# A change to a kernel

A Trainium2 kernel in raw Bass. Each change is traced through the code before it is run; then its result is given, and at the end why.

## The inputs

From the reference program:

~~~python
D_MODEL = 1024
BATCH = 1
SEQ = 512
DEPTH = 1
DEC_BATCH = 8
DEC_SEQ = 1
PAST_LEN = 4096
PAGE_SIZE = 128
RET_HEADS = 4
RET_DK = 128
RET_DV = 128
RET_WIDTH = RET_HEADS * RET_DV
SSD_HEADS = 8
SSD_HEAD_DIM = 64
SSD_WIDTH = SSD_HEADS * SSD_HEAD_DIM
SSD_GROUPS = 2
SSD_STATE = 128
CONV_WIDTH = 4
CONV_CH = SSD_WIDTH + 2 * SSD_GROUPS * SSD_STATE
MIX_WIDTH = RET_WIDTH + SSD_WIDTH
CHUNK = 128
MEM_TOKENS = 256
X_HEADS = 4
X_HEAD_DIM = D_MODEL // X_HEADS
D_FF = 2816
ROPE_BASE = 10000.0
EPS = 1e-6
Q_END = RET_HEADS * RET_DK
K_END = Q_END + RET_HEADS * RET_DK
V_END = K_END + RET_WIDTH
G_END = V_END + RET_WIDTH
Z_END = G_END + SSD_WIDTH
XBC_END = Z_END + CONV_CH
IN_PROJ_WIDTH = XBC_END + SSD_HEADS
kernel_name = 'hymba_retnet_ssd_macaron_memxattn_step'
~~~

The reference program's inputs, by name, type and shape:

~~~text
x_prompt: float32 [1, 512, 1024]
x_sample: float32 [8, 1, 1024]
mem_prompt: float32 [1, 256, 1024]
state_ret: float32 [1, 8, 4, 128, 128]
state_ssm: float32 [1, 8, 8, 64, 128]
state_conv: float32 [1, 8, 3, 1024]
cache_mem_k: float32 [1, 8, 256, 4, 256]
cache_mem_v: float32 [1, 8, 256, 4, 256]
ffn1_norm: float32 [1, 1024]
ffn1_w1: float32 [1, 1024, 2816]
ffn1_w3: float32 [1, 1024, 2816]
ffn1_w2: float32 [1, 2816, 1024]
mix_norm: float32 [1, 1024]
w_in: float32 [1, 1024, 3592]
ret_gn_gain: float32 [1, 512]
conv_w: float32 [1, 4, 1024]
conv_b: float32 [1, 1024]
dt_bias: float32 [1, 8]
A_log: float32 [1, 8]
D_skip: float32 [1, 8]
ssd_norm: float32 [1, 512]
w_out: float32 [1, 1024, 1024]
x_norm: float32 [1, 1024]
mem_norm: float32 [1, 1024]
w_xq: float32 [1, 1024, 1024]
w_xk: float32 [1, 1024, 1024]
w_xv: float32 [1, 1024, 1024]
w_xo: float32 [1, 1024, 1024]
ffn2_norm: float32 [1, 1024]
ffn2_w1: float32 [1, 1024, 2816]
ffn2_w3: float32 [1, 1024, 2816]
ffn2_w2: float32 [1, 2816, 1024]
final_norm: float32 [1024]
~~~

## The kernel

This version passes the check below. Parts that the changes do not touch are left out, as marked.

~~~python
from contextlib import ExitStack
import numpy as np
import concourse.bass as bass
from concourse import mybir
F32 = mybir.dt.float32
F32R = mybir.dt.float32r
ALU = mybir.AluOpType
ACT = mybir.ActivationFunctionType
AX_X = mybir.AxisListType.X
P = 128
D = 1024
DT = D // P
SEQ = 512
NS = 8
T = NS + SEQ
HT = T // 2
BANK = 512
# ... lines 18 to 20 left out
HR = 4
HS = 8
HP = 64
SG = 2
CH = 128
NCH = SEQ // CH
MEM = 256
MT = MEM // P
XH = 4
TAPS = 4
EPS = 1e-6
RK_SCALE = 128.0 ** -0.5
# ... lines 33 to 38 stand in the diff
LEAD = 3
RING = 4
RAW = 2
GAMMA = [float(np.exp(np.log1p(-np.exp2(np.float64(-5.0 - h))))) for h in range(HR)]
STAGE_LIST = [
# ... lines 44 to 57 left out
NORM_LIST = [("ffn1", 8, T), ("mix", 8, T), ("mem", 8, MEM), ("ssd", 5, T), ("x", 8, T), ("ffn2", 8, T),
             ("final", 8, T)]
SPLIT_LIST = [("ffn1", 8), ("mix", 8), ("mem", 8), ("ret", 4), ("ssd", 4), ("x", 8), ("ffn2", 8)]
# ... lines 61 to 78 left out
UNIT_COLS = [s.cols for s in STAGES.values() for _ in range(s.units)]
# ... lines 80 to 86 left out
def tables():
# ... lines 88 to 94 left out
    i = np.arange(CH)
    diff = i[None, :] - i[:, None]
    dmat = np.where(diff >= 0, np.exp(log_g[:, None, None] * np.maximum(diff, 0)), 0.0) * RK_SCALE
    q_dec = np.exp(log_g[:, None] * (i[None, :] + 1.0))
    k_dec = np.exp(log_g[None, :] * (CH - 1.0 - i[:, None])) * RK_SCALE
# ... lines 100 to 103 left out
    mask = np.where(diff >= 0, 0.0, NEG)
# ... lines 105 to 113 left out
def build(nc, A):
    ctx = ExitStack()
    with ctx:
        def sb(name, shape, dt=F32, stack=ctx):
            return stack.enter_context(nc.sbuf_tensor(name, shape, dt))
        def sem(name):
            return ctx.enter_context(nc.semaphore(name))
        ps = ctx.enter_context(nc.psum_tensor("ps", [P, 8 * BANK], F32))
        def bank(b, n=BANK, at=0, rows=P, row0=0):
            return ps[row0:row0 + rows, b * BANK + at:b * BANK + at + n]
        def half(b, x):
            return ps[:, (b + x) * BANK:(b + x) * BANK + HT]
        def tile_halves(b):
            return ps[:, b * BANK:(b + 2) * BANK].rearrange("p (a c) -> p a c", a=2)[:, :, 0:HT]
        def two(ap):
            return ap.rearrange("p (a c) -> p a c", a=2)
        def f32(ap):
            return ap.bitcast(F32)
        h = sb("h", [P, DT, T])
        x_hi = sb("x_hi", [P, DT, T], F32R)
        x_lo = sb("x_lo", [P, DT, T], F32R)
        w_raw = [sb(f"w_raw{i}", [P, KH * P]) for i in range(RAW)]
        w_hi_t = [sb(f"w_hi{i}", [P, KH * P], F32R) for i in range(RING)]
        w_lo_t = [sb(f"w_lo{i}", [P, KH * P], F32R) for i in range(RING)]
        gains = sb("gains", [P, 6 * DT + HR + HR])
        square = sb("square", [P, 2 * P + 8 + LOW])
        xf = sb("xf", [P, 2, T])
        sq = sb("sq", [P, 2, T])
        sq_sum = sb("sq_sum", [P, T])
        rstd = sb("rstd", [P, T])
        row_std = sb("row_std", [P, 2, TOKT + MT])
# ... lines 145 to 147 left out
        fold = square[:, 2 * P + 8:2 * P + 8 + LOW]
        GAIN0 = {"ffn1": 0, "mem": 8, "mix": 16, "x": 24, "ffn2": 32, "final": 40, "ret": 48, "ssd": 52}
# ... lines 150 to 152 left out
        gu_hi = sb("gu_hi", [P, FT, T], F32R, ffn)
        gu_lo = sb("gu_lo", [P, FT, T], F32R, ffn)
        ffn.close()
        mix = ExitStack()
        def region(name, cols, *groups):
            out = []
            for g in groups:
                part = ExitStack()
                out += [sb(n, shape, F32R if n.endswith("_hi") or n.endswith("_lo") else F32, part)
                        for n, shape in g]
                part.close()
            sb("hold_" + name, [P, cols], F32, mix)
# ... lines 165 to 172 left out
        g_t, ret_lo, pick_q_hi, qr_hi, att_0 = region("g", HT4, [("g_t", [P, HR, T])],
                                                             [("ret_lo", [P, HR, T])],
                                                             [("pick_q_hi", [LOW + NS, NS, P]),
                                                              ("qr_hi", [LOW + NS, 2 * P])],
                                                             [("att_0", [P, XH, SEQ])])
        z_t, ssd_lo, att_1 = region("z", HT4, [("z_t", [P, 4, T])], [("ssd_lo", [P, 4, T])],
                                    [("att_1", [P, XH, SEQ])])
        ret_s, c_ret, mem_t, mem_k, ob_lo = region("h", HT4,
                                            [("ret_s", [P, 2, HR * P]), ("c_ret", [P, 2 * HR * CH + HR])],
# ... lines 182 to 203 stand in the diff
        conv_w = small[:, 0:TAPS * 8].rearrange("p (t n) -> p t n", t=TAPS)
        conv_b, dt_bias, a_log, d_skip = small[:, 32:40], small[:, 40:48], small[:, 48:56], small[:, 56:60]
        conv_s = sb("conv_s", [P, TAPS, 8 * NS], F32, mix)
        conv_last = sb("conv_last", [P, 8, TAPS - 1], F32, mix)
        wdt = sb("wdt", [P, DT * HS], F32, mix)
        wdt_hi = sb("wdt_hi", [P, DT * HS], F32R, mix)
        wdt_lo = sb("wdt_lo", [P, DT * HS], F32R, mix)
        NDT = TOKT * HS
        dts = sb("dts", [P, 10, NDT], F32, mix)
        dt_x, dt_ab, dt_e, dt_u, dt_d, dt_m, dt_t, a_dt, dt_r, a_cum = (dts[:, i, :] for i in range(10))
        a_exp = sb("a_exp", [P, HS], F32, mix)
        decay = sb("decay", [P, 2, NCH * HS], F32, mix)
        att_s = sb("att_s", [P, 2, 3 * XH], F32, mix)
        att_c = sb("att_c", [P, 2, 4 * NS * 2], F32, mix)
        def chunk(c):
            return slice(NS + c * CH, NS + (c + 1) * CH)
# ... lines 220 to 229 left out
        y_rows = cb[0:NS, 0, NS:T]
        q_mask, c_mask = cb[:, 1, NS:NS + HR * NS * NS], cb[:, 1, NS + HR * NS * NS:NS + (HR + SG) * NS * NS]
# ... lines 232 to 234 left out
        pick_h = flat(x_hi)[0:LOW + HR, DT * MEM:DT * MEM + HR * P].rearrange("p (h c) -> p h c", h=HR)
        inv_parts = flat(x_lo)[0:LOW + HR, DT * MEM:DT * MEM + T]
        inv_hi, inv_lo = inv_parts[0:HR, :], inv_parts[LOW:LOW + HR, :]
        pick_r = flat(x_hi)[0:LOW + NS * XH, 0:NS * XH * P].rearrange("p (r c) -> p r c", r=NS * XH)
        sr = flat(x_lo)[0:LOW + NS * XH, 0:MEM]
        mix.close()
# ... lines 241 to 262 left out
        def unit_hi(v, j, cols):
            nc.scalar.wait_ge(w_loaded[j % RAW], w_load_count(v, j))
            nc.scalar.wait_ge(unit_done, v - RING + 1)
            nc.scalar.activation(w_hi_t[j][:, 0:cols], w_raw[j % RAW][:, 0:cols], ACT.Copy).then_inc(w_hi, 1)
# ... lines 267 to 270 left out
        def unit_lo(v, j, cols):
            nc.vector.wait_ge(w_hi, v + 1)
            nc.vector.tensor_tensor(w_lo_t[j][:, 0:cols], w_raw[j % RAW][:, 0:cols], f32(w_hi_t[j][:, 0:cols]),
                                    ALU.subtract).then_inc(w_lo, 1)
# ... lines 275 to 284 left out
        def split_first(v):
            nc.scalar.wait_ge(w_loaded[v % RAW], 16 * (v // RAW + 1))
            nc.scalar.activation(w_hi_t[v][:, 0:UNIT_COLS[v]], w_raw[v % RAW][:, 0:UNIT_COLS[v]],
                                 ACT.Copy).then_inc(w_hi, 1)
# ... lines 289 to 303 left out
        def tile_products(slot, blocks, b, operand, k0, first, last, width=T, ready=None, within=None):
# ... lines 305 to 318 left out
        def gemm(stage, operand, ready, ready0, per_tile=1, width=T, after=None, norm=None):
            blocks = stage.cols // P
# ... lines 321 to 349 left out
        def norm_square(name, n, source, i=None):
            w = NORM_COLS[name]
            nc.scalar.wait_ge(sq_added, SQ0[name] + n if i is None else i * 2 + (SQ0[name] + n))
            nc.scalar.activation(sq[:, n % 2, 0:w], source, ACT.Square).then_inc(sq_done, 1)
# ... lines 354 to 376 left out
        def norm_rows_act(name):
            root, _, n = row_parts(name)
# ... lines 379 to 395 left out
        def norm_rstd_act(name, b=4):
# ... lines 397 to 401 left out
            nc.scalar.activation(rstd[:, lead:w], bank(b, w - lead), ACT.Copy).then_inc(rstd_done, 1)
        def gained_hi(name, k, source, dest):
            nc.scalar.activation(dest, source, ACT.Copy, scale=gain(name, k)).then_inc(x_hi_done, 1)
        def gained_lo(name, k, source, hi, dest, count):
            nc.vector.wait_ge(x_hi_done, count)
            nc.vector.scalar_tensor_tensor(out=dest, in0=source, scalar=gain(name, k), in1=f32(hi), op0=ALU.mult,
                                           op1=ALU.subtract).then_inc(x_lo_done, 1)
# ... lines 409 to 416 left out
        def h_tile_act(name, n, i=None):
            k = n if i is None else i * 2 + n
            norm_square(name, n, h[:, k, :], i)
            if isinstance(k, int):
                nc.scalar.activation(x_hi[:, k, :], h[:, k, :], ACT.Copy, scale=gain(name, k)).then_inc(x_hi_done, 1)
            else:
                nc.scalar.activation(x_hi[:, k, :], h[:, k, :], ACT.Copy,
                                     scale=gains[:, bass.ds(k + GAIN0[name], 1)]).then_inc(x_hi_done, 1)
        def h_tile_dve(name, n, i=None):
# ... lines 426 to 428 left out
            nc.vector.scalar_tensor_tensor(out=x_lo[:, k, :], in0=h[:, k, :], scalar=g, in1=f32(x_hi[:, k, :]),
                                           op0=ALU.mult, op1=ALU.subtract).then_inc(x_lo_done, 1)
# ... lines 431 to 436 left out
        def ffn_act(up, down, norm, next_norm, f):
            up, down = STAGES[up], STAGES[down]
            norm_of_h_act(norm)
            def up_turn(i):
                for j in range(RING):
# ... lines 442 to 446 left out
                    else:
                        ahead(unit_hi, up, i, j)
                        nc.scalar.wait_ge(gu_done, i * 2 + (f * FT + jj + 1))
                        nc.scalar.activation(gu_hi[:, i * 2 + jj, :], xf[:, jj, :], ACT.Copy).then_inc(gu_hi_done, 1)
# ... lines 451 to 461 left out
        def ffn_dve(up, down, norm, next_norm, f):
            up, down = STAGES[up], STAGES[down]
            norm_of_h_dve(norm)
            def up_turn(i):
                for j in range(RING):
# ... lines 467 to 482 left out
                    nc.vector.tensor_tensor(gu_lo[:, i * 2 + jj, :], product, f32(gu_hi[:, i * 2 + jj, :]),
                                            ALU.subtract).then_inc(gu_lo_done, 1)
# ... lines 485 to 496 left out
            turns(nc.vector, down, down_turn)
        mix_loaded = sem("mix_loaded")
        pads_clear = sem("pads_clear")
        dt_w_hi = sem("dt_w_hi")
# ... lines 501 to 506 stand in the diff
        dt_raw = sem("dt_raw")
        dt_abs = sem("dt_abs")
        dt_exp = sem("dt_exp")
        dt_one = sem("dt_one")
# ... lines 511 to 536 left out
        ssd_sd_done = sem("ssd_sd_done")
# ... lines 538 to 540 left out
        ssd_s_done = sem("ssd_s_done")
        ssm_stored = sem("ssm_stored")
        mem_loaded = sem("mem_loaded")
        gates_done = sem("gates_done")
        RET_TABLES = 2 * HR * CH
        CDEC = [float(np.exp(np.log1p(-np.exp2(np.float64(-5.0 - i))) * CH)) for i in range(HR)]
# ... lines 547 to 557 left out
        def v4(ap, n=HR):
            return ap.rearrange("p (h c) -> p h c", h=n)
        def qk_dve():
# ... lines 561 to 564 left out
            for j in range(8):
# ... lines 566 to 572 left out
                for lo, hi in ((0, 64), (64, 0)):
                    src = ps[hi:hi + 64, b * BANK:(b + 2) * BANK].rearrange("p (a c) -> p a c", a=2)[:, :, 0:HT]
# ... lines 575 to 579 left out
                if j == 0:
                    ahead(unit_lo, W_QK, 0, 0)
                    nc.vector.wait_ge(dt_w_hi, 1)
                    nc.vector.tensor_tensor(wdt_lo[:, :], wdt[:, :], f32(wdt_hi[:, :]),
                                            ALU.subtract).then_inc(dt_w_lo, 1)
        def qk_act():
            nc.scalar.wait_ge(mix_loaded, 96)
            nc.scalar.activation(wdt_hi[:, :], wdt[:, :], ACT.Copy).then_inc(dt_w_hi, 1)
            for j in range(8):
                ahead(unit_hi, W_QK, j // RING, j % RING)
        def token_cols(t):
            return chunk(t) if t < NCH else slice(0, P)
        def v_pe():
            nc.tensor.wait_ge(dt_w_lo, 1)
            for k in range(DT):
                cut = slice(k * HS, (k + 1) * HS)
                for a in range(2):
                    cols = slice(a * HT, (a + 1) * HT)
                    mm = three(bank(6 + a, HT, rows=HS), wdt_hi[:, cut], wdt_lo[:, cut], x_hi[:, k, cols],
# ... lines 599 to 602 left out
            for j in range(4):
                nc.tensor.wait_ge(w_lo, W_V.u0 + j + 1)
                for t in range(TOKT):
                    for kk in range(2):
                        k = 2 * j + kk
                        x_h, x_l = x_hi[:, k, token_cols(t)], x_lo[:, k, token_cols(t)]
                        w_h, w_l = (w[j][:, kk * BANK:(kk + 1) * BANK] for w in (w_hi_t, w_lo_t))
# ... lines 610 to 615 left out
        def v_act():
            nc.scalar.activation(a_exp[:, :], a_log, ACT.Exp).then_inc(a_exp_done, 1)
            for j in range(4):
                ahead(unit_hi, W_V, 0, j)
                if j == 0:
                    nc.scalar.wait_ge(dt_first, 1)
                    nc.scalar.wait_ge(rot_done, 8)
                    nc.scalar.activation(two(xf[0:HS, 0, :]), tile_halves(6)[0:HS], ACT.Copy).then_inc(dt_copied, 1)
            nc.scalar.wait_ge(unit_done, W_V.u0 + 4)
            for t in range(NCH):
# ... lines 626 to 633 stand in the diff
            nc.scalar.activation(dt_u, dt_u, ACT.Ln).then_inc(dt_log, 1)
        def v_dve():
            for j in range(4):
                ahead(unit_lo, W_V, 0, j)
# ... lines 638 to 640 left out
            nc.vector.wait_ge(dt_raw, 1)
            do(nc.vector.tensor_tensor(heads(dt_x), heads(bank(5, NDT)),
                                       row_parts("mix")[1].unsqueeze(2).to_broadcast([P, TOKT, HS]), ALU.mult))
            do(nc.vector.tensor_tensor(heads(dt_x), heads(dt_x),
# ... lines 645 to 650 stand in the diff
            do(nc.vector.tensor_scalar(dt_m, dt_d, 0.0, None, ALU.is_equal))
            nc.vector.tensor_tensor(dt_d, dt_d, dt_m, ALU.add).then_inc(dt_one, 1)
            nc.vector.wait_ge(dt_one, 1)
            do(nc.vector.reciprocal(dt_t, dt_d))
# ... lines 655 to 660 left out
            nc.vector.scalar_tensor_tensor(out=heads(a_dt), in0=heads(dt_r), scalar=-1.0,
                                           in1=a_exp[:, :].unsqueeze(1).to_broadcast([P, TOKT, HS]),
                                           op0=ALU.mult, op1=ALU.mult).then_inc(dt_done, 1)
        def ret_a_pe(c):
            if c == 0:
                nc.tensor.wait_ge(rot_done, 8)
                nc.tensor.wait_ge(vs_done, 1)
# ... lines 668 to 670 left out
            for i in range(HR):
                nc.tensor.matmul(bank(4, CH, i * CH), k_t[:, i, chunk(c)], q_t[:, i, chunk(c)], start=True, stop=True)
                mm = nc.tensor.transpose(bank(5, P, i * P), k_t[:, i, chunk(c)], ident)
            mm.then_inc(ret_a, 1)
        def ret_b_pe(c):
# ... lines 676 to 679 left out
            for i in range(HR):
                cut = slice(i * P, (i + 1) * P)
                nc.tensor.matmul(bank(6, CH, i * CH), v_t[:, c, cut], ret_w[:, cut], start=True, stop=c == 0)
                if c:
                    nc.tensor.matmul(bank(6, CH, i * CH), ret_s[:, (c - 1) % 2, cut], ret_qd[:, cut],
# ... lines 685 to 689 left out
        def ret_a_dve(c):
# ... lines 691 to 693 left out
            nc.vector.tensor_tensor(ret_w[:, :], bank(4), c_ret[:, 0:HR * CH], ALU.mult)
            nc.vector.tensor_tensor(v4(ret_k[:, :]), v4(bank(5)),
                                    c_ret[:, RET_TABLES:RET_TABLES + HR].unsqueeze(2).to_broadcast([P, HR, P]),
                                    ALU.mult)
            nc.vector.tensor_tensor(v4(ret_qd[:, :]), q_t[:, :, chunk(c)], v4(c_ret[:, HR * CH:2 * HR * CH]),
# ... lines 699 to 710 left out
        def ret_b_act(c):
            nc.scalar.wait_ge(ret_b, c + 1)
            nc.scalar.activation(q_t[:, :, chunk(c)], v4(bank(6)), ACT.Copy).then_inc(ret_y, 1)
# ... lines 714 to 716 left out
            gemm(W_XBC, x_tiles, x_lo_done, SPLIT0["mix"], after=after)
        def xbc_act():
            nc.scalar.wait_ge(pads_clear, 1)
# ... lines 720 to 729 left out
        def xbc_dve():
            do = own_v.do
            nc.vector.wait_ge(pads_clear, 1)
# ... lines 733 to 762 left out
        def conv_s_dve():
# ... lines 764 to 770 left out
            nc.vector.tensor_tensor(total.rearrange("p (n b) -> p n b", b=NS),
                                    total.rearrange("p (n b) -> p n b", b=NS),
                                    conv_b.unsqueeze(2).to_broadcast([P, 8, NS]), ALU.add).then_inc(conv_s_sum, 1)
# ... lines 774 to 780 left out
        def cum_pe():
            nc.tensor.wait_ge(dt_done, 1)
            nc.tensor.wait_ge(ret_w_done, NCH)
# ... lines 784 to 786 left out
        def cum_dve():
# ... lines 788 to 792 left out
            nc.vector.tensor_tensor(decay[:, 0, :], bank(4, n, n), a_cum[:, 0:n], ALU.subtract).then_inc(cum_diff, 1)
        def cum_act():
            nc.scalar.wait_ge(cum_diff, 1)
            nc.scalar.activation(decay[:, :, :], decay[:, :, :], ACT.Exp).then_inc(decay_done, 1)
            nc.scalar.activation(dt_e[0:NS, 0:HS], a_dt[0:NS, NCH * HS:TOKT * HS], ACT.Exp).then_inc(a_s_exp, 1)
        def ssd_a_pe(c):
            if c == 0:
                nc.tensor.wait_ge(xc_done, 8)
                nc.tensor.wait_ge(cum_diff, 1)
                nc.tensor.wait_ge(ret_y, NCH)
                nc.tensor.wait_ge(ret_s_done, NCH)
# ... lines 804 to 857 left out
        def ssd_b_dve(c):
# ... lines 859 to 864 left out
            if c == 0:
                nc.vector.tensor_copy(ssd_s[:, :], bank(5)).then_inc(ssd_s_done, 1)
            else:
                nc.vector.wait_ge(ssd_sd_done, c)
                nc.vector.tensor_tensor(ssd_s[:, :], ssd_sd[:, :], bank(5), ALU.add).then_inc(ssd_s_done, 1)
        def ssd_a_act(c):
# ... lines 871 to 873 left out
            nc.scalar.activation(ssd_e[:, :], ps[:, 6 * BANK:8 * BANK], ACT.Exp).then_inc(ea_done, 1)
            nc.scalar.activation(b_tok[:, :], bank(5, SG * P), ACT.Copy).then_inc(b_tok_done, 1)
            nc.scalar.wait_ge(lmat_raw, c + 1)
            nc.scalar.activation(ssd_l[:, :], ssd_l[:, :], ACT.Exp).then_inc(lmat_done, 1)
        def ssd_pool(c):
# ... lines 879 to 888 left out
            nc.gpsimd.tensor_tensor(v4(xdd[:, :], HS), v4(xdt[:, :], HS),
                                    decay[:, 0, heads].unsqueeze(2).to_broadcast([P, HS, HP]),
                                    ALU.mult).then_inc(xdd_done, 1)
            if c:
                nc.gpsimd.wait_ge(ssd_s_done, c)
                nc.gpsimd.tensor_tensor(v4(ssd_sd[:, :], HS), v4(ssd_s[:, :], HS),
                                        decay[:, 1, heads].unsqueeze(2).to_broadcast([P, HS, HP]),
                                        ALU.mult).then_inc(ssd_sd_done, 1)
            if c + 1 < NCH:
                au_pool(c + 1)
        def au_pool(c):
            if c == 0:
                nc.gpsimd.wait_ge(dt_done, 1)
                nc.gpsimd.wait_ge(ret_b, NCH)
            else:
                nc.gpsimd.wait_ge(ssd_a, c)
            nc.gpsimd.tensor_tensor(v4(ssd_au[:, :], HS), upper.unsqueeze(1).to_broadcast([P, HS, CH]),
                                    a_dt[:, c * HS:(c + 1) * HS].unsqueeze(2).to_broadcast([P, HS, CH]),
                                    ALU.mult).then_inc(au_done, 1)
        def gz_pe():
# ... lines 909 to 911 left out
            gemm(W_GZ, x_tiles, x_lo_done, SPLIT0["mix"], after=after)
# ... lines 913 to 942 left out
                    if j < 7:
                        ssd_b_dve(j // 2)
        def mem_square(n):
            if n == 0:
# ... lines 947 to 953 stand in the diff
        decb_raw = sem("decb_raw")
        decb_done = sem("decb_done")
        block_done = sem("block_done")
        state_loaded = [sem(f"state_loaded{i}") for i in range(3)]
# ... lines 958 to 961 left out
        state_stored = [sem(f"state_stored{i}") for i in range(3)]
# ... lines 963 to 979 left out
        def smp_rows_pe():
            nc.tensor.wait_ge(ssd_y, NCH)
            nc.tensor.wait_ge(ssd_s_done, NCH)
            nc.tensor.wait_ge(rstd_done, NORM_AT["mem"] + 1)
            for i in range(HR):
                nc.tensor.transpose(bank(4, P, i * P, rows=NS), k_t[:, i, 0:NS], ident)
                nc.tensor.transpose(bank(5, P, i * P, rows=NS), cx[:, i, 0:NS], ident)
            for g in range(SG):
                mm = nc.tensor.transpose(bank(6, P, g * P, rows=NS), cb[:, g, 0:NS], ident)
            mm.then_inc(smp_rows, 1)
        def decb_pe():
            nc.tensor.wait_ge(dm_done, 1)
            nc.tensor.wait_ge(lmat_raw, NCH)
# ... lines 993 to 1024 stand in the diff
                                                     op0=ALU.mult, op1=ALU.add)
            else:
                nc.vector.wait_ge(state_decayed, p - HR + 1)
                ins = nc.vector.tensor_tensor(piece, piece, outer, ALU.add)
            ins.then_inc(state_done, 1)
        def y_pe(p):
# ... lines 1031 to 1036 left out
            if p < HR:
                n, w, out = NS, P, bank(7, P, p * P, rows=NS)
                mask = [q_mask[:, (p * NS + b) * NS:(p * NS + b + 1) * NS] for b in range(NS)]
            else:
                g, q = (p - HR) // 2, (p - HR) % 2
# ... lines 1042 to 1048 stand in the diff
            nc.vector.wait_ge(smp_loaded, 16)
            nc.vector.wait_ge(xc_done, 9)
            nc.vector.wait_ge(rot_done, 8)
            column = own_column.rearrange("p (a b) -> p a b", a=NS).unsqueeze(1)
            for out, source, n in ((q_mask, q_t[:, :, 0:NS], HR), (c_mask, cb[:, SG:2 * SG, 0:NS], SG)):
                ins = nc.vector.tensor_tensor(out.rearrange("p (h a b) -> p h a b", h=n, a=NS),
                                              source.unsqueeze(3).to_broadcast([P, n, NS, NS]),
                                              column.to_broadcast([P, n, NS, NS]), ALU.mult)
            ins.then_inc(masks_done, 1)
        def y_rows_act(n):
# ... lines 1059 to 1061 left out
            nc.scalar.activation(y_rows, bank(7, rows=NS), ACT.Copy).then_inc(y_rows_done, 1)
        def y_back_pe(n):
# ... lines 1064 to 1068 left out
            for i in range(4):
                mm = nc.tensor.transpose(bank(6, NS, i * NS), y_rows[:, i * P:(i + 1) * P], ident[0:NS, 0:NS])
            mm.then_inc(y_back, 1)
        def rs_r_act():
            nc.scalar.wait_ge(y_back, 1)
            nc.scalar.wait_ge(masks_done, 1)
            nc.scalar.activation(q_t[:, :, 0:NS], v4(bank(6, HR * NS)), ACT.Copy).then_inc(rs_r, 1)
# ... lines 1076 to 1081 left out
        eye_s = ident[0:NS, 0:NS]
        def spread_ones(out, rows, n):
            return nc.gpsimd.tensor_tensor(out, fold[0:rows, 0:n].unsqueeze(2).to_broadcast([rows, n, P]),
                                           ones[0:rows, :].unsqueeze(1).to_broadcast([rows, n, P]), ALU.mult)
        def smp_pool():
            def block(p):
# ... lines 1088 to 1100 stand in the diff
                g, q = (p - HR) // 2, (p - HR) % 2
                return A[ssd][g][:, q * PIECE:(q + 1) * PIECE]
            def load(p):
# ... lines 1104 to 1116 stand in the diff
                nc.gpsimd.tensor_tensor(piece, piece,
                                        decb[:, :].rearrange("p (b h) -> p b h", b=NS)[:, 4 * q:4 * q + 4,
                                                                                       4 * g:4 * g + 4]
                                        .unsqueeze(3).to_broadcast([P, 4, 4, HP]), ALU.mult).then_inc(state_decayed, 1)
            nc.gpsimd.wait_ge(vs_done, 1)
            nc.gpsimd.wait_ge(ssd_b, NCH)
            nc.gpsimd.wait_ge(a_s_exp, 1)
            nc.gpsimd.tensor_tensor(dm[:, :].rearrange("p (b h) -> p b h", b=NS),
                                    dt_e[0:NS, 0:HS].unsqueeze(1).to_broadcast([NS, NS, HS]),
# ... lines 1126 to 1137 stand in the diff
            for p in range(PIECES):
                store(p)
                if p + 2 < PIECES:
                    block(p + 2)
                    if p + 2 >= HR:
                        decay(p + 2)
                if p + 3 < PIECES:
                    load(p + 3)
            nc.gpsimd.dma_start(A["o_conv_p"], conv_last[:, :, :]).then_inc(ssm_stored, 16)
# ... lines 1147 to 1153 stand in the diff
        def gn_act(i):
            nc.scalar.wait_ge(gn_centred, i + 1)
            nc.scalar.activation(q_t[:, i, NS:T], bank(6), ACT.Copy)
            nc.scalar.activation(gn_s[:, i, NS:T], bank(6), ACT.Square).then_inc(gn_squared, 1)
# ... lines 1158 to 1160 left out
        def gn_s_act():
            nc.scalar.wait_ge(gn_centred, HR + 1)
            nc.scalar.activation(q_t[:, :, 0:NS], v4(bank(6, HR * NS)), ACT.Copy)
            nc.scalar.activation(gn_s[:, :, 0:NS], v4(bank(6, HR * NS)), ACT.Square).then_inc(gn_squared, 1)
# ... lines 1165 to 1172 left out
        def gn_var_pe(n):
            nc.tensor.wait_ge(gn_squared, HR + n)
            w = GN_COLS[n].stop - GN_COLS[n].start
            for i in range(HR):
                mm = nc.tensor.matmul(bank(6, w, rows=HR), pick_mean[:, i * HR:(i + 1) * HR], gn_s[:, i, GN_COLS[n]],
                                      start=i == 0, stop=i == HR - 1)
            mm.then_inc(gn_var, 1)
        def gn_std_act(n):
            w = GN_COLS[n].stop - GN_COLS[n].start
            nc.scalar.wait_ge(gn_var, n + 1)
            nc.scalar.activation(GN_INV[n], bank(6, w, rows=HR), ACT.Sqrt, bias=eps[0:HR, :]).then_inc(gn_std, 1)
# ... lines 1184 to 1186 left out
        def gn_hi_act(n):
# ... lines 1188 to 1190 left out
            nc.scalar.activation(inv_hi[:, GN_COLS[n]], GN_INV[n], ACT.Copy).then_inc(gn_inv_hi, 1)
        def gn_lo_dve(n):
            nc.vector.wait_ge(gn_inv_hi, n + 1)
            nc.vector.tensor_tensor(inv_lo[:, GN_COLS[n]], GN_INV[n], f32(inv_hi[:, GN_COLS[n]]),
                                    ALU.subtract).then_inc(gn_inv_lo, 1)
# ... lines 1196 to 1214 left out
        def ret_hi_act(i):
# ... lines 1216 to 1219 left out
            nc.scalar.activation(ret_hi[:, i, :], xf[:, i % 2, :], ACT.Copy).then_inc(x_hi_done, 1)
        def ret_lo_dve(i):
            nc.vector.wait_ge(x_hi_done, SPLIT0["ret"] + i + 1)
            nc.vector.tensor_tensor(ret_lo[:, i, :], xf[:, i % 2, :], f32(ret_hi[:, i, :]),
                                    ALU.subtract).then_inc(x_lo_done, 1)
        def gated_dve(n):
            if n == 0:
                nc.vector.wait_ge(gates_done, 8)
                nc.vector.wait_ge(ssd_y, NCH)
# ... lines 1229 to 1256 left out
        def ssd_hi_act(k):
            nc.scalar.wait_ge(xf_done, MADE0["ssd"] + k + 1)
            nc.scalar.activation(ssd_hi[:, k, :], xf[:, k % 2, :], ACT.Copy).then_inc(x_hi_done, 1)
        def ssd_lo_dve(k):
            nc.vector.wait_ge(x_hi_done, SPLIT0["ssd"] + k + 1)
            nc.vector.tensor_tensor(ssd_lo[:, k, :], xf[:, k % 2, :], f32(ssd_hi[:, k, :]),
                                    ALU.subtract).then_inc(x_lo_done, 1)
# ... lines 1264 to 1341 left out
        def mem_v_act(mt):
            nc.scalar.wait_ge(unit_done, W_XV.u0 + 8)
            nc.scalar.activation(mem_v[:, mt, :], ps[:, 2 * mt * BANK:(2 * mt + 2) * BANK],
                                 ACT.Copy, scale=row_parts("mem")[1][:, mt:mt + 1]).then_inc(pair_free[mt], 1)
# ... lines 1346 to 1433 left out
        def q_rows_act(i):
# ... lines 1435 to 1439 left out
            nc.scalar.activation(qr_hi[0:NS, :], bank(4, MEM, rows=NS), ACT.Copy).then_inc(qr_hi_done, 1)
        def q_rows_dve(i):
            nc.vector.wait_ge(qr_hi_done, i + 1)
            nc.vector.tensor_tensor(qr_hi[LOW:LOW + NS, :], bank(4, MEM, rows=NS), f32(qr_hi[0:NS, :]),
                                    ALU.subtract).then_inc(qr_lo_done, 1)
# ... lines 1445 to 1485 left out
        def picks_pool():
            nc.gpsimd.wait_ge(unit_done, W_OUT.u0 + 8)
            nc.gpsimd.memset(f32(qr_hi[:, :]), 0.0).then_inc(picks_made, 1)
            spread_ones(pick_q_hi[:, :, :], LOW + NS, NS).then_inc(picks_made, 1)
        def pick_rows_pool():
            nc.gpsimd.wait_ge(unit_done, W_XQ.u0 + 8)
            spread_ones(pick_r, LOW + NROW, NROW).then_inc(picks_made, 1)
# ... lines 1493 to 1556 left out
        def o_pe(n):
            i, b = n // 2, O_BANKS[n % 4]
            if n == 0:
                nc.tensor.wait_ge(at_done, NCH)
# ... lines 1561 to 1566 left out
        def o_act(n):
            nc.scalar.wait_ge(o_done, n + 1)
            nc.scalar.activation(o_tiles(n)[0][:, NS:T], bank(O_BANKS[n % 4]), ACT.Copy).then_inc(o_hi, 1)
        def o_dve(n):
            nc.vector.wait_ge(o_hi, n + 1)
            hi, lo = o_tiles(n)
            nc.vector.tensor_tensor(lo[:, NS:T], bank(O_BANKS[n % 4]), f32(hi[:, NS:T]), ALU.subtract).then_inc(o_lo, 1)
        def cache_pool():
            picks_pool()
            for i in range(3):
                nc.gpsimd.wait_ge(state_stored[i], 16 * len(range(i, PIECES, 3)))
# ... lines 1578 to 1600 left out
        def s_probs_act():
            nc.scalar.wait_ge(spr_done, 1)
            nc.scalar.wait_ge(unit_done, W_XQ.u0 + 8)
            nc.scalar.activation(sr[0:NROW, :], s_rows[:, :], ACT.Copy).then_inc(sr_hi_done, 1)
        def s_lo_dve():
            nc.vector.wait_ge(sr_hi_done, 1)
            nc.vector.tensor_tensor(sr[LOW:LOW + NROW, :], s_rows[:, :], f32(sr[0:NROW, :]), ALU.subtract).then_inc(sr_lo_done, 1)
        def s_spread_pe(b):
# ... lines 1609 to 1611 left out
            elif b == 1:
                nc.tensor.wait_ge(ex_done, NCH)
# ... lines 1614 to 1713 left out
        def _(sp):
# ... lines 1715 to 1735 left out
        def _(act):
# ... lines 1737 to 1765 left out
        def _(dve):
# ... lines 1767 to 1773 left out
            ffn_dve("up1", "down1", "ffn1", "mix", 0)
            norm_of_h_dve("mix")
# ... lines 1776 to 1789 left out
        def _(pe):
            ffn_pe("up1", "down1", "ffn1", 0)
            gemm(W_QK, x_tiles, x_lo_done, SPLIT0["mix"], norm="mix")
# ... lines 1793 to 1804 left out
        def _(pool):
            norm_clear(pool)
            for n in range(DT):
                norm_add("ffn1", n, eng=pool)
            pool.wait_ge(unit_done, U_MIX)
            for dst, src in ((rope[:, :, :], "c_rope"), (c_ret[:, :], "c_ret"), (triangle[:, :], "c_triangle"),
# ... lines 1811 to 1816 stand in the diff
            pool.wait_ge(ret_stored, 16)
            pool.dma_start(mem_t[:, :, :], A["memT"]).then_inc(mem_loaded, 16)
            for c in range(NCH):
                ssd_pool(c)
# ... lines 1821 to 1829 left out
            pool.wait_ge(ssm_stored, 48)
            for i in range(3):
                pool.wait_ge(state_stored[i], 16 * len(range(i, PIECES, 3)))
# ... lines 1833 to 1840 left out
def lay_out(i):
# ... lines 1842 to 1859 left out
    a["small"] = cat([i["conv_w"][0].reshape(TAPS, 8, P).transpose(2, 0, 1).reshape(P, TAPS * 8),
                      columns(i["conv_b"][0]), np.broadcast_to(i["dt_bias"][0], (P, HS)),
                      np.broadcast_to(i["A_log"][0], (P, HS)),
                      columns(np.repeat(i["D_skip"][0], HP))], 1)
# ... lines 1864 to 1868 left out
    a["st_ret"] = i["state_ret"][0].transpose(1, 2, 0, 3).reshape(HR, P, NS * P)
    a["st_ssm"] = i["state_ssm"][0].reshape(NS, SG, 4, HP, P).transpose(1, 4, 0, 2, 3).reshape(SG, P, -1)
# ... lines 1871 to 1874 left out
OUTS = {"o_y": (P, DT, T), "o_ret_p": (P, HR * P), "o_ssm_p": (P, HS * HP), "o_conv_p": (P, 8, TAPS - 1),
        "o_conv_s": (P, TAPS - 1, 8 * NS), "o_ret_s": (HR, P, NS * P), "o_ssm_s": (SG, P, NS * 4 * HP),
# ... lines 1877 to 1900 left out
~~~

## The check

Each version is built for the chip and then run in the instruction-level simulator with its race detector on. The run must end, and the outputs must be finite and agree with the reference within bounds. A version can fail by a data race, a semaphore race, a deadlock, NaN or inf, wrong values, a read of memory that it has not written, or a refusal by the build. The simulator fills memory that was never written with NaN and refuses most reads of bytes that still belong to an earlier tile.

## Change 1, to the kernel above

~~~diff
--- before.py
+++ after.py
@@ -33,6 +33,7 @@
 X_SCALE = 256.0 ** -0.5
 NEG = -1.0e30
 LOW = 32
+R3 = 2 * LOW + NS
 PIECE = NS * P
 PIECES = 8
 TOKT = 5
@@ -182,22 +183,22 @@
                                             [("mem_t", [P, 8, MEM])], [("mem_k", [P, 8, MEM])],
                                             [("ob_lo", [P, 4, T])])
         (v_t, ret_w, ret_k, ret_qd, rope, conv_in,
-         b_tok, ssd_s, ssd_sd, ssd_au, ssd_l, ssd_e, xdt, xdd,
-         ks, xdts, bs, dm, decb, blocks, state,
+         ssd_au, ssd_l, ssd_e, xdt, xdd, b_tok, ssd_sd, ssd_s,
+         ks_hi, xdts_hi, bs_hi, dm, decb, blocks_hi, state,
          ret_hi,
          cache, s_rows, s_stat, y_out) = region("scratch", 6528,
                          [("v_t", [P, NCH, HR * P]), ("ret_w", [P, HR * CH]), ("ret_k", [P, HR * P]),
                           ("ret_qd", [P, HR * CH]), ("rope", [P, 2, T]), ("conv_in", [P, 2, SEQ + TAPS - 1])],
-                         [("b_tok", [P, SG * P]), ("ssd_s", [P, HS * HP]), ("ssd_sd", [P, HS * HP]),
-                          ("ssd_au", [P, HS * CH]), ("ssd_l", [P, HS * CH]), ("ssd_e", [P, HS * CH]),
-                          ("xdt", [P, HS * HP]), ("xdd", [P, HS * HP])],
-                         [("ks", [NS, HR * P]), ("xdts", [NS, HS * HP]), ("bs", [NS, SG * P]),
-                          ("dm", [NS, NS * HS]), ("decb", [P, NS * HS]), ("blocks", [NS, 2, PIECE]),
+                         [("ssd_au", [P, HS * CH]), ("ssd_l", [P, HS * CH]), ("ssd_e", [P, HS * CH]),
+                          ("xdt", [P, HS * HP]), ("xdd", [P, HS * HP]), ("b_tok", [P, SG * P]),
+                          ("ssd_sd", [P, HS * HP]), ("ssd_s", [P, HS * HP])],
+                         [("ks_hi", [R3, HR * P]), ("xdts_hi", [R3, HS * HP]), ("bs_hi", [R3, SG * P]),
+                          ("dm", [NS, NS * HS]), ("decb", [P, NS * HS]), ("blocks_hi", [R3, 2, PIECE]),
                           ("state", [P, 3, PIECE])],
                          [("ret_hi", [P, HR, T])],
                          [("cache", [P, 3, 2048]), ("s_rows", [NS * XH, MEM]), ("s_stat", [NS * XH, 4])],
                          [("y_out", [P, DT, T])])
-        vs = sb("vs", [NS, HR * P], F32, mix)
+        vs = sb("vs", [R3, HR * P], F32R, mix)
         triangle = sb("triangle", [P, 3 * P], F32, mix)
         centre, upper, mask = (triangle[:, i * P:(i + 1) * P] for i in range(3))
         small = sb("small", [P, TAPS * 8 + 8 + 8 + 8 + 4], F32, mix)
@@ -501,6 +502,7 @@
         dt_w_lo = sem("dt_w_lo")
         dve_step = sem("dve_step")
         rot_done = sem("rot_done")
+        vs_hi_done = sem("vs_hi_done")
         vs_done = sem("vs_done")
         dt_first = sem("dt_first")
         dt_copied = sem("dt_copied")
@@ -626,8 +628,11 @@
                 ins = nc.scalar.activation(v_t[:, t, :], bank(t), ACT.Copy, scale=row_std[:, 1, t:t + 1])
                 if t % 2:
                     ins.then_inc(pair_free[t // 2], 1)
-            nc.scalar.activation(vs[:, :], bank(4, rows=NS), ACT.Copy,
-                                 scale=row_std[0:NS, 1, NCH:NCH + 1]).then_inc(vs_done, 1)
+            nc.scalar.wait_ge(pads_clear, 2)
+            for r in (0, 2 * LOW):
+                ins = nc.scalar.activation(vs[r:r + NS, :], bank(4, rows=NS), ACT.Copy,
+                                           scale=row_std[0:NS, 1, NCH:NCH + 1])
+            ins.then_inc(vs_hi_done, 1)
             nc.scalar.wait_ge(dt_abs, 1)
             nc.scalar.activation(dt_e, dt_ab, ACT.Exp, scale=-1.0).then_inc(dt_exp, 1)
             nc.scalar.wait_ge(dt_one, 1)
@@ -645,6 +650,10 @@
                                        dt_bias.unsqueeze(1).to_broadcast([P, TOKT, HS]), ALU.add))
             nc.vector.scalar_tensor_tensor(out=dt_ab, in0=dt_x, scalar=-1.0, in1=dt_x, op0=ALU.mult,
                                            op1=ALU.max).then_inc(dt_abs, 1)
+            nc.vector.wait_ge(vs_hi_done, 1)
+            nc.vector.scalar_tensor_tensor(out=vs[LOW:LOW + NS, :], in0=bank(4, rows=NS),
+                                           scalar=row_std[0:NS, 1, NCH:NCH + 1], in1=f32(vs[0:NS, :]), op0=ALU.mult,
+                                           op1=ALU.subtract).then_inc(vs_done, 1)
             nc.vector.wait_ge(dt_exp, 1)
             do(nc.vector.tensor_scalar(dt_u, dt_e, 1.0, None, ALU.add))
             do(nc.vector.tensor_scalar(dt_d, dt_u, -1.0, None, ALU.add))
@@ -947,7 +956,9 @@
                 nc.scalar.wait_ge(mem_loaded, 16)
             norm_square("mem", n, mem_t[:, n, :])
         smp_rows = sem("smp_rows")
+        smp_clear = sem("smp_clear")
         ks_done = sem("ks_done")
+        smp_lo_done = sem("smp_lo_done")
         xdts_done = sem("xdts_done")
         a_s_exp = sem("a_s_exp")
         dm_done = sem("dm_done")
@@ -993,32 +1004,42 @@
             nc.tensor.matmul(bank(7, NS * HS, 128), ones[0:NS, :], dm[:, :], start=True, stop=True).then_inc(decb_raw, 1)
         def smp_rows_act():
             nc.scalar.wait_ge(smp_rows, 1)
-            nc.scalar.wait_ge(ssm_stored, 16)
-            nc.scalar.activation(ks[:, :], bank(4, rows=NS), ACT.Copy, scale=RK_SCALE)
-            nc.scalar.activation(bs[:, :], bank(6, SG * P, rows=NS), ACT.Copy).then_inc(ks_done, 1)
+            nc.scalar.wait_ge(smp_clear, 3)
+            for r in (0, LOW):
+                nc.scalar.activation(ks_hi[r:r + NS, :], bank(4, rows=NS), ACT.Copy, scale=RK_SCALE)
+                nc.scalar.activation(bs_hi[r:r + NS, :], bank(6, SG * P, rows=NS), ACT.Copy).then_inc(ks_done, 1)
+            nc.scalar.wait_ge(xdts_done, 1)
+            for r in (0, 2 * LOW):
+                ins = nc.scalar.activation(xdts_hi[r:r + NS, :], y_rows, ACT.Copy)
+            ins.then_inc(ks_done, 1)
             nc.scalar.wait_ge(decb_raw, 1)
             nc.scalar.activation(decb[:, :], bank(7, NS * HS, 128), ACT.Copy).then_inc(decb_done, 1)
         def smp_rows_dve():
             nc.vector.wait_ge(smp_rows, 1)
-            nc.vector.wait_ge(ssm_stored, 16)
-            nc.vector.tensor_tensor(v4(xdts[:, :], HS), v4(bank(5, rows=NS), HS),
+            nc.vector.tensor_tensor(v4(y_rows, HS), v4(bank(5, rows=NS), HS),
                                     dt_r[0:NS, NCH * HS:TOKT * HS].unsqueeze(2).to_broadcast([NS, HS, HP]),
                                     ALU.mult).then_inc(xdts_done, 1)
+            nc.vector.wait_ge(ks_done, 3)
+            nc.vector.scalar_tensor_tensor(out=ks_hi[2 * LOW:R3, :], in0=bank(4, rows=NS), scalar=RK_SCALE,
+                                           in1=f32(ks_hi[0:NS, :]), op0=ALU.mult, op1=ALU.subtract)
+            nc.vector.tensor_tensor(bs_hi[2 * LOW:R3, :], bank(6, SG * P, rows=NS), f32(bs_hi[0:NS, :]), ALU.subtract)
+            nc.vector.tensor_tensor(xdts_hi[LOW:LOW + NS, :], y_rows, f32(xdts_hi[0:NS, :]),
+                                    ALU.subtract).then_inc(smp_lo_done, 1)
+        BUFFER = (0, 2, 1)
         def outer_pe(p):
             if p == 0:
-                nc.tensor.wait_ge(ks_done, 1)
-                nc.tensor.wait_ge(xdts_done, 1)
+                nc.tensor.wait_ge(smp_lo_done, 1)
             else:
                 nc.tensor.wait_ge(state_done, p)
             nc.tensor.wait_ge(block_done, p + 1)
-            rows = ks[:, p * P:(p + 1) * P] if p < HR else bs[:, (p - HR) // 2 * P:((p - HR) // 2 + 1) * P]
+            rows = ks_hi[:, p * P:(p + 1) * P] if p < HR else bs_hi[:, (p - HR) // 2 * P:((p - HR) // 2 + 1) * P]
             for a in range(2):
-                mm = nc.tensor.matmul(bank(4 + a), rows, blocks[:, p % 2, a * BANK:(a + 1) * BANK],
+                mm = nc.tensor.matmul(bank(4 + a), rows, blocks_hi[:, p % 2, a * BANK:(a + 1) * BANK],
                                       start=True, stop=True)
             mm.then_inc(outer_done, 1)
         def state_dve(p):
             nc.vector.wait_ge(outer_done, p + 1)
-            outer, piece = ps[:, 4 * BANK:4 * BANK + PIECE], state[:, p % 3, :]
+            outer, piece = ps[:, 4 * BANK:4 * BANK + PIECE], state[:, BUFFER[p % 3], :]
             if p < HR:
                 nc.vector.wait_ge(state_loaded[p % 3], 16 * (p // 3 + 1))
                 ins = nc.vector.scalar_tensor_tensor(out=piece, in0=piece, scalar=GAMMA[p], in1=outer,
@@ -1042,7 +1063,7 @@
                 n, w, out = NS // 2, 4 * HP, bank(7, 4 * HP, g * 4 * HP, rows=NS)
                 mask = [c_mask[:, (g * NS + 4 * q + b) * NS:(g * NS + 4 * q + b + 1) * NS] for b in range(4)]
             for b in range(n):
-                mm = nc.tensor.matmul(out, mask[b], state[:, p % 3, b * w:(b + 1) * w],
+                mm = nc.tensor.matmul(out, mask[b], state[:, BUFFER[p % 3], b * w:(b + 1) * w],
                                       start=b == 0 and (p < HR or q == 0), stop=b == n - 1 and (p < HR or q == 1))
             mm.then_inc(y_done, 1)
         def masks_dve():
@@ -1088,13 +1109,13 @@
                 if p >= 2:
                     nc.gpsimd.wait_ge(outer_done, p - 1)
                 if p < HR:
-                    n, w, source, own = NS, P, vs[:, p * P:(p + 1) * P], eye_s
+                    n, w, source, own = NS, P, vs[:, p * P:(p + 1) * P], fold[0:R3, 0:NS]
                 else:
                     g, q = (p - HR) // 2, (p - HR) % 2
-                    n, w, source, own = 4, 4 * HP, xdts[:, g * 4 * HP:(g + 1) * 4 * HP], eye_s[:, 4 * q:4 * q + 4]
-                nc.gpsimd.tensor_tensor(blocks[:, p % 2, :].rearrange("p (b c) -> p b c", b=n),
-                                        source.unsqueeze(1).to_broadcast([NS, n, w]),
-                                        own.unsqueeze(2).to_broadcast([NS, n, w]), ALU.mult).then_inc(block_done, 1)
+                    n, w, source, own = 4, 4 * HP, xdts_hi[:, g * 4 * HP:(g + 1) * 4 * HP], fold[0:R3, 4 * q:4 * q + 4]
+                nc.gpsimd.tensor_tensor(blocks_hi[:, p % 2, :].rearrange("p (b c) -> p b c", b=n),
+                                        f32(source).unsqueeze(1).to_broadcast([R3, n, w]),
+                                        own.unsqueeze(2).to_broadcast([R3, n, w]), ALU.mult).then_inc(block_done, 1)
             def of_piece(retention, ssd, p):
                 if p < HR:
                     return A[retention][p]
@@ -1104,13 +1125,13 @@
                 if p >= 3:
                     nc.gpsimd.wait_ge(state_stored[p % 3], 16 * (p // 3))
                     nc.gpsimd.wait_ge(y_done, p - 2)
-                nc.gpsimd.dma_start(state[:, p % 3, :], of_piece("st_ret", "st_ssm", p)).then_inc(state_loaded[p % 3], 16)
+                nc.gpsimd.dma_start(state[:, BUFFER[p % 3], :], of_piece("st_ret", "st_ssm", p)).then_inc(state_loaded[p % 3], 16)
             def store(p):
                 nc.gpsimd.wait_ge(state_done, p + 1)
-                nc.gpsimd.dma_start(of_piece("o_ret_s", "o_ssm_s", p), state[:, p % 3, :]).then_inc(state_stored[p % 3], 16)
+                nc.gpsimd.dma_start(of_piece("o_ret_s", "o_ssm_s", p), state[:, BUFFER[p % 3], :]).then_inc(state_stored[p % 3], 16)
             def decay(p):
                 g, q = (p - HR) // 2, (p - HR) % 2
-                piece = state[:, p % 3, :].rearrange("p (b h c) -> p b h c", b=4, h=4)
+                piece = state[:, BUFFER[p % 3], :].rearrange("p (b h c) -> p b h c", b=4, h=4)
                 nc.gpsimd.wait_ge(state_loaded[p % 3], 16 * (p // 3 + 1))
                 if p == HR:
                     nc.gpsimd.wait_ge(decb_done, 1)
@@ -1126,12 +1147,16 @@
                                     eye_s.unsqueeze(2).to_broadcast([NS, NS, HS]), ALU.mult).then_inc(dm_done, 1)
             nc.gpsimd.dma_start(c_smp, A["c_smp"]).then_inc(smp_loaded, 16)
             load(0)
+            for t in (ks_hi, bs_hi, xdts_hi):
+                nc.gpsimd.memset(f32(t[:, :]), 0.0).then_inc(smp_clear, 1)
+            load(1)
             nc.gpsimd.wait_ge(ssd_s_done, NCH)
             nc.gpsimd.dma_start(A["o_ssm_p"], ssd_s[:, :]).then_inc(ssm_stored, 16)
             block(0)
-            load(1)
             block(1)
+            nc.gpsimd.wait_ge(ssm_stored, 16)
             load(2)
+            nc.gpsimd.wait_ge(smp_lo_done, 1)
             nc.gpsimd.wait_ge(unit_done, W_XK.u0)
             nc.gpsimd.memset(f32(inv_parts), 0.0).then_inc(pick_h_made, 1)
             spread_ones(pick_h, LOW + HR, HR).then_inc(pick_h_made, 1)
@@ -1147,7 +1172,7 @@
             nc.gpsimd.dma_start(A["o_conv_s"], conv_s[:, 1:TAPS, :]).then_inc(ssm_stored, 16)
         def gn_centre_pe(i):
             if i == 0:
-                nc.tensor.wait_ge(ks_done, 1)
+                nc.tensor.wait_ge(smp_lo_done, 1)
             else:
                 nc.tensor.wait_ge(gn_squared, i)
             nc.tensor.matmul(bank(6), centre, q_t[:, i, NS:T], start=True, stop=True).then_inc(gn_centred, 1)
@@ -1811,6 +1836,7 @@
                              (small[:, :], "small"), (wdt[:, :], "wdt"), (conv_s[:, 0:TAPS - 1, :], "conv_s")):
                 pool.dma_start(dst, A[src]).then_inc(mix_loaded, 16)
             nc.gpsimd.memset(conv_in[:, :, 0:TAPS - 1], 0.0).then_inc(pads_clear, 1)
+            nc.gpsimd.memset(f32(vs[:, :]), 0.0).then_inc(pads_clear, 1)
             pool.wait_ge(ret_s_done, NCH)
             pool.dma_start(A["o_ret_p"], ret_s[:, (NCH - 1) % 2, :]).then_inc(ret_stored, 16)
             au_pool(0)
~~~

### Trace

1. The diff, hunk by hunk.
- Constants: `R3 = 2 * LOW + NS` = 72.
- Scratch region: group 2 is reordered; in group 3 `ks`, `xdts`, `bs`, `blocks` become 72-row F32R tiles; `vs` becomes `[R3, 512]` F32R.
- Semaphores `vs_hi_done`, `smp_clear`, `smp_lo_done`.
- `v_act`/`v_dve`: `vs` rows 0, 32, 64 from bank 4.
- `smp_rows_act`/`smp_rows_dve`: hi and lo rows from banks 4 and 6 and from `y_rows`; both `ssm_stored` waits go.
- `outer_pe`, `state_dve`, `y_pe`, `load`, `store`, `decay`: 72-row operands and `BUFFER = (0, 2, 1)`.
- `block`: 72 rows, with `fold[0:R3, ...]`.
- `smp_pool`: three memsets, `load(1)` moved before the `ssd_s_done` wait, `ssm_stored` wait before `load(2)`, new `smp_lo_done` wait.
- `gn_centre_pe(0)` waits for `smp_lo_done`; Pool clears `vs` and increments `pads_clear`.

2. Layout of scratch, in fp32 columns. New group 2: `ssd_au` 0-1024, `ssd_l` 1024-2048, `ssd_e` 2048-3072, `xdt` 3072-3584, `xdd` 3584-4096, `b_tok` 4096-4352, `ssd_sd` 4352-4864, `ssd_s` 4864-5376.
Group 3: `ks_hi` 0-512, `xdts_hi` 512-1024, `bs_hi` 1024-1280, `dm` 1280-1344, `decb` 1344-1408, `blocks_hi` 1408-3456, `state` 3456-6528.
The total, 6528, equals the held size. A tile's per-partition bytes do not depend on its row count, so `vs` does not grow there either. Space closes.

3. `state` slots: slot 0 is 3456-4480, slot 1 is 4480-5504, slot 2 is 5504-6528. With `BUFFER`, p=0 uses slot 0, p=1 slot 2, p=2 slot 1, p=3 slot 0, p=7 slot 2.
Loads, stores, decay, `state_dve` and `y_pe` all use `BUFFER[p % 3]`, while the semaphores keep `p % 3`. The map is one to one, so this closes.

4. Does `load(1)` in its earlier place hit live data? Slot 2 starts at 5504, past `ssd_s` (5376). It meets only group 1's `conv_in` (4624-5654), an earlier phase. `ssd_a_pe(0)` waits `xc_done` 8, and Pool has `ssd_b` at NCH by then. No conflict with group 2.

5. Does `load(2)` hit live data? Slot 1, 4480-5504, covers the rest of `ssd_sd` and all of `ssd_s`. It follows `wait_ge(ssd_s_done, NCH)` and the new `wait_ge(ssm_stored, 16)`, so both the last DVE write and the outgoing DMA are finished. Closed.

6. Does `load(0)` hit live data? Slot 0, 3456-4480, covers part of `xdt`, all of `xdd` and `b_tok`, and `ssd_sd` 4352-4480, its first 128 columns. The waits before `load(0)` in `smp_pool` are `vs_done` 1, `ssd_b` NCH and `a_s_exp` 1. Then come the `dm` product, the `c_smp` load and `load(0)`. `wait_ge(ssd_s_done, NCH)` comes only after `load(1)`.
The reader of `ssd_sd` is DVE in `ssd_b_dve(3)`: `nc.vector.wait_ge(ssd_sd_done, c)` and then `tensor_tensor(ssd_s[:, :], ssd_sd[:, :], bank(5), ALU.add).then_inc(ssd_s_done, 1)`.

7. Could one of Pool's three waits imply that this DVE read is over? `vs_done` and `a_s_exp` come from before or around the cumulative stage. `ssd_b` counts PE's chunk products, and the DVE add consumes bank 5 of that chunk, so `ssd_b` at 4 precedes the add rather than following it. The body of `ssd_b_pe` and lines 859-864 are left out, but the first printed signal after the read is the fourth `ssd_s_done`.
Pool's last printed wait on that semaphore before `load(0)` is `wait_ge(ssd_s_done, c)` in `ssd_pool(3)`, value 3, which covers `ssd_b_dve(2)`. `ssd_b_dve(3)` runs inside the gate stage's DVE turn, among other DVE work, so Pool can get ahead. Lines 1821-1829 are left out; no printed line there adds a wait.

8. Was this overlap new? In the old order `ssd_sd` sat at 768-1280 and slot 0 covered most of `ssd_e` and part of `xdt`, so the early `load(0)` did not touch `ssd_sd`. The reorder moves it under slot 0. The DMA write of `st_ret[0]` into 4352-4480 and the DVE read of the same bytes have nothing between them that orders them.
The Trainium skill's DMA page gives the completion semaphore as the ordering a kernel author has; here the DMA's issue would have to wait on DVE's completion, and does not.

9. Do the memsets hit live data? `ks_hi` and `xdts_hi` lie on `ssd_au`, read by PE in `ssd_a`; `bs_hi` on `ssd_l`, an operand of chunk products. They follow `ssd_b` NCH. The printed lines show no later reader; this closes as far as they go.

10. `vs` rows. Pool clears it and raises `pads_clear` to 2; ACT waits 2, writes rows 0-7 and 64-71 and increments `vs_hi_done`; DVE waits that and writes rows 32-39. `block(0)` follows `vs_done`. `ret_a_pe(0)` also waits `vs_done`, so bank 4 is not rewritten under DVE. The `dt_exp` wait comes after `dt_abs` was already raised, so no cycle forms. The waits for `pads_clear` 1 follow the first of two Pool increments on one queue. Closed.

11. Terms of the product: k rows are hi, hi, lo and v rows hi, lo, hi, giving hi·hi + hi·lo + lo·hi. For `bs_hi`/`xdts_hi` the rows match likewise. Rows between are zeroed. `fold` needs an identity at rows 64-71; its table lines are left out, though `square` spans all 128 partitions. Not decided.

12. `smp_rows`: DVE raises `xdts_done` before it waits `ks_done` 3; ACT raises 2, waits `xdts_done`, then raises the third. No cycle. `y_rows` borrows B's chunk columns after `smp_rows`, which waited `ssd_y` NCH. The PSUM reads are one per DVE instruction. Bank 6 is protected for `gn_centre_pe(0)` by `smp_lo_done`, which the last DVE read precedes. `block(4)` reads `xdts_hi` after Pool's own `smp_lo_done` wait. Closed.

13. Weighing. One fault stands: `load(0)` writes `ssd_sd`'s first 128 columns while `ssd_b_dve(3)` may still read them. The missing order exists on every schedule, so the race detector should report it before any output is compared; wrong values would be the lesser form. The forecast is a data race between Pool's DMA into slot 0 and DVE's read of `ssd_sd`, unless an unprinted wait orders them.

Verdict before the run: it fails with a data race (chance of passing: 8 in 100).

### Result

The version failed with a data race.

~~~text
RaceCondition: Single-core race (core 0)
WRITE(state) without proper synchronization with prior op WRITE(ssd_sd) which is Pool instruction #43, but this WRITE is only synchronized with Pool instructions through #42. The current op is SDMA packets on SWDGE queue 0 (qPoolDynamic) engines 0,1,2,3,4,5,6,7,8,9,10,11,12,13,14,15 (#9 on engine 0).
Prior Instruction I-7847 :  PL TensorTensor wait:S[ssd_s_done]>=3 out=[dt.float32@ssd_sd_set:[[512, 128], [1, 512]]] in=[dt.float32@ssd_s_set:[[512, 128], [1, 512]], dt.float32@decay_set+56:[[64, 128], [1, 8], [0, 64]]] op=AluOpType.mult  update:S[ssd_sd_done]++1
Current Instruction I-7853 :  PL DMACopy out=[dt.float32@state_set:[[3072, 128], [1, 1024]]] in=[dt.float32@in_st_ret_set:[[1024, 128], [1, 1024]]] queue=qPoolDynamic mode=Copy oob_is_err=True cce_op=AluOpType.bypass single_packet=False ant_dge_precooked=False  update:S[state_loaded0]+=16
~~~

## Trying a fix

Steps 6 to 8 found it. I-7853 is `load(0)`; I-7847, Pool #43, is the `ssd_sd` product in `ssd_pool(3)`, known only through #42. The message names this write; the steps name its DVE reader. Moving `load(0)` behind `wait_ge(ssd_s_done, NCH)` orders both and keeps the layout.

~~~diff
--- before.py
+++ after.py
@@ -1147,9 +1147,9 @@
                                     eye_s.unsqueeze(2).to_broadcast([NS, NS, HS]), ALU.mult).then_inc(dm_done, 1)
             nc.gpsimd.dma_start(c_smp, A["c_smp"]).then_inc(smp_loaded, 16)
-            load(0)
             for t in (ks_hi, bs_hi, xdts_hi):
                 nc.gpsimd.memset(f32(t[:, :]), 0.0).then_inc(smp_clear, 1)
             load(1)
             nc.gpsimd.wait_ge(ssd_s_done, NCH)
+            load(0)
             nc.gpsimd.dma_start(A["o_ssm_p"], ssd_s[:, :]).then_inc(ssm_stored, 16)
             block(0)
~~~

The fourth `ssd_s_done` follows the DVE add, which waited for `ssd_sd_done` 3, so Pool #43 and the read both precede slot 0's write. No new wait is added and no count changes, and the fourth `ssd_s_done` needs nothing that `load(0)` raises, so no cycle appears. `load(1)` stays early at 5504, clear of group 2. What remains is what the race hid: `conv_in` under slot 2, the memsets, and `fold` at rows 64 to 71, which rests on left-out table lines. A pass is likely. Chance of passing: 82 in 100.

The patched version passed the check.

The pass confirms that `load(0)` behind `wait_ge(ssd_s_done, NCH)` removes the race, with no second fault in the simulator; the patched version was not run on a chip. This cures the fault: the transfer now follows Pool's product and DVE's add. It gives up the early start of `load(0)`, which can no longer overlap `ssd_b_dve(3)`. `BUFFER`, the reordered tiles and the early `load(1)` stay. No hunk was tested alone.

## Why change 1 failed

Issue order on Pool does not show that an earlier Pool instruction has completed. This comes from the message and from the Trainium skill's GPSIMD page, by which completion gates only what waits on the instruction's semaphore. A DMA that Pool issues over bytes of its own product therefore needs a wait or an explicit drain that proves the product finished. DVE's last read of `ssd_sd` was equally unordered with the DMA, so a chip can be harmed (not run). Before the change the early `load(0)` was safe from this by place, not by a wait.

The trace in hindsight. The forecast of a data race was right. Steps 6 to 8 decided it: the overlap 4352-4480 and the missing wait for the fourth `ssd_s_done`.

Step 13 did not name the reported pair. It forecast a report "between Pool's DMA into slot 0 and DVE's read of `ssd_sd`", a pair that was indeed unordered, but the message names Pool's own write, which the trace never set against the DMA.

Step 4 is false in "meets only group 1's `conv_in`": `cache` (0-6144), `s_rows` and `s_stat` also cover slot 2's columns, though in a later phase.

Step 7 rested on the left-out body of `ssd_b_pe` and on left-out Pool lines; the message confirms that no sufficient wait stood there. It also places `ssd_b_dve(3)` in the gate stage's turn, which the printed `if j < 7:` under left-out lines does not show. The pass of the patched version shows that step 11's doubt about `fold` did no harm within the check's bounds; the table itself is not printed.

To carry over. When tiles that share a region are reordered, recompute which buffer each early DMA lands on, and check that a wait proves the last writer as well as the last reader finished, the issuing engine's own instructions included.
